# A change to a kernel

A Trainium2 kernel in raw Bass. Each change is traced through the code before it is run; then its result is given, and at the end why.

## The inputs

From the reference program:

~~~python
D_MODEL = 1024
BATCH = 1
SEQ = 512
DEPTH = 2
DEC_BATCH = 8
DEC_SEQ = 16
PAST_LEN = 512
CHUNK = 64
N_EVEN = (DEPTH + 1) // 2
N_ODD = DEPTH // 2
HEAD_DIM = 64
MIX_WIDTH = D_MODEL
FOX_WIDTH = MIX_WIDTH // 2
FOX_HEADS = FOX_WIDTH // HEAD_DIM
RW_WIDTH = MIX_WIDTH - FOX_WIDTH
RW_HEADS = RW_WIDTH // HEAD_DIM
W_LORA = 64
A_LORA = 64
G_LORA = 128
FOX_COLS = 3 * FOX_WIDTH + FOX_HEADS
RW_OFF_W = 3 * RW_WIDTH
RW_OFF_A = RW_OFF_W + W_LORA
RW_OFF_G = RW_OFF_A + A_LORA
RW_COLS = RW_OFF_G + G_LORA
EVEN_IN = FOX_COLS + RW_COLS
Q_BLOCK = 128
GM_CHUNK = 128
GM_GROUPS = 8
GM_WIDTH = D_MODEL
GM_GDIM = GM_WIDTH // GM_GROUPS
D_FF = 2816
FFN_RES_SCALE = 0.5
RMS_EPS = 1e-6
LN_EPS = 1e-5
GN_EPS = 64e-5
kernel_name = 'fox_rwkv7_gmlp_streaming_step'
~~~

The reference program's inputs, by name, type and shape:

~~~text
x_prompt: float32 [1, 512, 1024]
x_sample: float32 [8, 16, 1024]
cache_fox_k: float32 [1, 8, 512, 8, 64]
cache_fox_v: float32 [1, 8, 512, 8, 64]
cache_fox_logf: float32 [1, 8, 512, 8]
state_rwkv: float32 [1, 8, 8, 64, 64]
state_rwkv_shift: float32 [1, 8, 1, 1792]
norm_g: float32 [2, 6, 1024]
ffn_w_in: float32 [2, 2, 1024, 5632]
ffn_w_out: float32 [2, 2, 2816, 1024]
even_w_in: float32 [1, 1024, 3336]
fox_bf: float32 [1, 8]
rw_mu: float32 [1, 1792]
rw_w0: float32 [1, 512]
rw_w2: float32 [1, 64, 512]
rw_a0: float32 [1, 512]
rw_a2: float32 [1, 64, 512]
rw_g2: float32 [1, 128, 512]
rw_kk: float32 [1, 512]
rw_ka: float32 [1, 512]
rw_rk: float32 [1, 8, 64]
rw_ln_g: float32 [1, 512]
rw_ln_b: float32 [1, 512]
even_w_out: float32 [1, 1024, 1024]
gm_w_in: float32 [1, 1024, 2048]
gm_ln_g: float32 [1, 1024]
gm_ln_b: float32 [1, 1024]
gm_w_s: float32 [1, 8, 128, 128]
gm_b_s: float32 [1, 8, 128]
gm_w_out: float32 [1, 1024, 1024]
~~~

## The kernel

This version passes the check below. Parts that the changes do not touch are left out, as marked.

~~~python
import math
from contextlib import ExitStack
import concourse.bass as bass
from concourse import mybir
F32 = mybir.dt.float32
F32R = mybir.dt.float32r
ALU = mybir.AluOpType
ACT = mybir.ActivationFunctionType
AX = mybir.AxisListType.X
P = 128
D = 1024
KD = D // P
SEQ = 512
NSEQ, NEW = 8, 16
TT = SEQ // P + NSEQ * NEW // P
TOK = TT * P
HALF = TOK // 2
# ... lines 18 to 20 left out
OUT_N = D // 512
FOXH, HEAD = 8, 64
# ... lines 23 to 27 left out
EVEN_BANKS = (4, 5, 6, 7, 0)
ODD_BANKS = (1, 2, 3, 4, 5)
# ... lines 30 to 36 left out
def columns(table):
    at, out = 0, {}
# ... lines 39 to 95 left out
def step_counts(steps):
    at, n = {}, 0
# ... lines 98 to 106 left out
def before(stage, what):
    total = 0
    for name, counts in STAGES.items():
        if name == stage:
            return total
        total += counts[what]
    raise KeyError(stage)
def build(nc, io):
    ctx = ExitStack()
    with ctx:
        def sb(name, shape, dt=F32):
            return ctx.enter_context(nc.sbuf_tensor(name, shape, dt))
        def sem(name):
            return ctx.enter_context(nc.semaphore(name))
        x = sb("x", [P, TT, D])
# ... lines 122 to 127 stand in the diff
                                        for n in ("state_raw", "streams_state"))
        pair_hi = [sb(f"pair_hi{i}", [P, KD, P], F32R) for i in range(2)]
        pair_lo = [sb(f"pair_lo{i}", [P, KD, P], F32R) for i in range(2)]
        row_raw = [sb(f"row_raw{i}", [P, 512]) for i in range(2)]
        with ExitStack() as unsplit:
            reset_p, reset_s, lt_odd, t9 = (unsplit.enter_context(nc.sbuf_tensor(n, [P, 512], F32))[:, :]
                                            for n in ("reset_p", "reset_s", "lt_odd", "rk"))
        row_hi = [sb(f"row_hi{i}", [P, 512], F32R) for i in range(2)]
        row_lo = [sb(f"row_lo{i}", [P, 512], F32R) for i in range(2)]
# ... lines 137 to 142 left out
        ident = sb("ident", [P, P])
        ones = sb("ones", [P, P])
        warm = sb("warm", [P, 1])
        eps = sb("eps", [P, 4])
        with ExitStack() as ffn:
# ... lines 148 to 151 left out
            for i in range(2, RING):
                row_hi.append(ffn.enter_context(nc.sbuf_tensor(f"row_hi{i}", [P, 512], F32R)))
                row_lo.append(ffn.enter_context(nc.sbuf_tensor(f"row_lo{i}", [P, 512], F32R)))
        with ExitStack() as even:
            def eb(name, shape, dt=F32):
                return even.enter_context(nc.sbuf_tensor(name, shape, dt))
# ... lines 158 to 161 left out
            with ExitStack() as fox:
                def fb(name, shape, dt=F32):
                    return fox.enter_context(nc.sbuf_tensor(name, shape, dt))
# ... lines 165 to 182 left out
            with ExitStack() as wkv:
                def wb(name, shape, dt=F32):
                    return wkv.enter_context(nc.sbuf_tensor(name, shape, dt))
# ... lines 186 to 196 left out
        with ExitStack() as odd:
            def ob(name, shape):
                return odd.enter_context(nc.sbuf_tensor(name, shape, F32))
            u_cols = ob("u_cols", [P, KD, TOK])
            ws, ws_t = ob("ws", [P, KD, P]), ob("ws_t", [P, KD, P])
# ... lines 202 to 208 stand in the diff
        tri_ones, tri_streams, causal = (att[n] for n in ("tri_ones", "tri_streams", "causal"))
        yflat = y[:, :, :].rearrange("p t d -> p (t d)")
        ktok = yflat[:, 0:TT * FOXW].rearrange("p (t c) -> p t c", c=FOXW)
        last_rows = yflat[0:9, 2560:2560 + 14 * P]
        prev = [norm_buf[:, D * i:D * i + 1 + TOK] for i in range(2)]
        c_rows = norm_buf[:, :].rearrange("p (h c) -> p h c", c=SEQ)
# ... lines 215 to 246 left out
        ps = ctx.enter_context(nc.psum_tensor("ps", [P, 8, 512], F32))
# ... lines 248 to 253 left out
        s_pair_read = [sem("gate_read"), sem("up_read")]
        s_hid_hi = sem("hid_hi_written")
        s_hid_lo = sem("hid_lo_written")
        s_row_raw = [sem("row_raw0"), sem("row_raw1")]
        s_row_hi = sem("row_hi_written")
        s_row_lo = sem("row_lo_written")
        s_row_mm = sem("row_products")
        s_out = sem("outputs_summed")
        s_evict = sem("outputs_read")
        s_gpost = sem("g_post_loaded")
        s_gpre = sem("g_pre_loaded")
        s_sq = [sem("post_squares"), sem("pre_squares")]
# ... lines 266 to 285 left out
            "prob_turned", "prob_t_by_act", "prob_t_by_dve", "fox_out", "fox_hi", "fox_lo"))
        s_rwc, s_parl, s_par, s_st = (sem(n) for n in ("rw_loaded", "rw_rows_loaded", "rw_parameters", "states_loaded"))
# ... lines 288 to 295 stand in the diff
        s_sel0, s_sel, s_qb0, s_qkn = (sem(n) for n in ("sel_all_cleared", "sel_all_set", "q_blocks_cleared", "qk_new_set"))
        s_kc = [sem(f"k_cache{i}_loaded") for i in range(2)]
# ... lines 298 to 303 left out
        block = ctx.enter_context(nc.Block())
# ... lines 305 to 310 left out
        def sp_pair(sp, n, src_of):
            for c in range(2):
# ... lines 313 to 320 stand in the diff
            act.activation(pair_hi[c][:, :, :], pair_raw[c][:, :, :], ACT.Copy).then_inc(s_pair_hi[c], 1)
        def dve_split_pair(dve, c, n):
            dve.wait_ge(s_pair_hi[c], n + 1)
            dve.tensor_tensor(pair_lo[c][:, :, :], pair_raw[c][:, :, :], pair_hi[c][:, :, :].bitcast(F32),
                              ALU.subtract).then_inc(s_pair_lo[c], 1)
        def ring(base):
# ... lines 327 to 340 stand in the diff
                pe.wait_ge(s_pair_lo[c], n + 2)
                pe.wait_ge(s_pair_read[c], n + 1)
                for k in range(KD):
                    for w, a in ((pair_hi, act_hi), (pair_hi, act_lo), (pair_lo, act_hi)):
                        for h in range(2):
                            mm = pe.matmul(ps[:, 2 * c + h, 0:HALF], w[c][:, k, :],
                                           a[:, k, h * HALF:(h + 1) * HALF],
                                           start=(k == 0 and w is pair_hi and a is act_hi),
                                           stop=(k == KD - 1 and w is pair_lo))
                mm.then_inc(s_pair_mm[c], 1)
        def pe_first_pair(pe, n, m=None):
            for c in range(2):
                pe.wait_ge(s_pair_lo[c], n + 2)
                pe.wait_ge(s_pair_read[c], n + 1)
            for h in range(2):
                if m is not None:
                    pe.wait_ge(s_alo, 5 * m + (5 if h else 3))
                for c in range(2):
                    for k in range(KD):
                        if m is not None and h == 0 and (c, k) in TURN_AT:
                            pe_turn(pe, m, 3 + c)
                        for w, a in ((pair_hi, act_hi), (pair_hi, act_lo), (pair_lo, act_hi)):
                            mm = pe.matmul(ps[:, 2 * c + h, 0:HALF], w[c][:, k, :],
                                           a[:, k, h * HALF:(h + 1) * HALF],
                                           start=(k == 0 and w is pair_hi and a is act_hi),
                                           stop=(k == KD - 1 and w is pair_lo))
                    if h:
                        mm.then_inc(s_pair_mm[c], 1)
# ... lines 369 to 389 stand in the diff
                    for t in range(TT):
                        if k == 0 and g % 2 == 0 and t == 0:
                            pe.wait_ge(s_evict, (group_base + g) * TT + 1)
                        if k == 0 and g % 2 == 1 and t == 3:
                            pe.wait_ge(s_evict, (group_base + g - 1) * TT + 3)
                        products(g, k, t)
                if by_row < kt:
                    for t in range(TT):
                        for k in range(by_row, kt):
                            if t == 0:
                                pe.wait_ge(s_row_lo, base + g * kt + k + 3)
                            if t >= 2 and k == by_row + 4 and m < NORMS:
                                if t == 2:
                                    pe.wait_ge(s_evict, (group_base + g) * TT + 1)
                                pe_turn(pe, m, t - 2)
                            products(g, k, t)
        def wait_output(eng, g, t, kt, base, group_base):
            if t < TT - 1:
# ... lines 408 to 415 stand in the diff
                    split(i)
                done = until
                for t in range(TT if last or g < groups - 1 else 0):
                    evict(g, t)
        def ffn_counts(stage, c):
            return (before(stage, 0) + c * FF_K, before(stage, 1) + c * (OUT_N * FF_K),
                    before(stage, 1) // 2 + c * (OUT_N * FF_K // 2), before(stage, 2) + c * OUT_N)
        LOAD_AHEAD, SPLIT_AHEAD = 8, 4
        def first_pair_of(stage, c=0):
            n = before(stage, 0) + c * FF_K
            if stage == "even_in":
                src = lambda half: ew_in[:, :, half * P:(half + 1) * P]
            elif stage == "gm_in":
                src = lambda half: gm_in.rearrange("(k p) n -> p k n", p=P)[:, :, half * P:(half + 1) * P]
            else:
                f = int(stage[-1])
                w_in = io["ffn_w_in"][f // 2, f % 2].rearrange("(k p) n -> p k n", p=P)
                src = lambda half: w_in[:, :, c * FF_K * P + half * D_FF:c * FF_K * P + half * D_FF + P]
            return lambda sp: sp_pair(sp, n, src)
# ... lines 435 to 446 left out
        def pe_ffn(pe, f, m, m_next):
            for c in range(FF_CHUNKS):
                n0, r0, _, g0 = ffn_counts(f"ffn{f}", c)
                if c:
                    pe.wait_ge(s_evict, g0 * TT - 1)
# ... lines 452 to 454 left out
                for h in range(2):
                    pe.wait_ge(s_pair_read[h], n0 + FF_K + 1)
# ... lines 457 to 461 left out
        def act_ffn(act, f, m):
            for c in range(FF_CHUNKS):
                n0, r0, h0, g0 = ffn_counts(f"ffn{f}", c)
                def tile(j, last):
                    act.wait_ge(s_pair_mm[0], n0 + j + 2)
                    act.wait_ge(s_pair_read[1], n0 + j + 1)
                    act.activation(silu[:, :, :], wide(0), ACT.Silu).then_inc(s_pair_read[0], 1)
                    if not last:
                        act_split_pair(act, 0, n0 + j + 1)
                    act.wait_ge(s_pair_read[1], n0 + j + 2)
                    act.activation(halves(hid_hi, j), hid[:, :, :], ACT.Copy).then_inc(s_hid_hi, 1)
# ... lines 473 to 485 left out
        def dve_ffn(dve, f):
            for c in range(FF_CHUNKS):
                n0, r0, h0, g0 = ffn_counts(f"ffn{f}", c)
                hb = hid_base(f, c)
                def tile(j, last):
# ... lines 491 to 493 left out
                    dve.wait_ge(s_pair_read[0], n0 + j + 2)
                    dve.wait_ge(s_hid_lo, hb + j + 1)
                    dve.tensor_tensor(hid[:, :, :], silu[:, :, :], wide(2), ALU.mult).then_inc(s_pair_read[1], 1)
                    dve.wait_ge(s_hid_hi, hb + j + 1)
                    dve.tensor_tensor(halves(hid_lo, j), hid[:, :, :], halves(hid_hi, j).bitcast(F32),
                                      ALU.subtract).then_inc(s_hid_lo, 1)
# ... lines 500 to 506 left out
                def split(i):
                    if i > 1:
                        dve_split_row(dve, i, r0)
                    if i == OUT_N * FF_K - SPLIT_AHEAD and (f < 3 or c == 0):
                        split_ahead(dve, dve_split_pair, n0 + FF_K)
                def evict(g, t):
                    wait_output(dve, g, t, FF_K, r0, g0)
                    bank = (ODD_BANKS if g % 2 else EVEN_BANKS)[t]
                    dst = y[:, t, g * 512:(g + 1) * 512]
                    if c == 0:
                        dve.tensor_copy(dst, ps[:, bank, :]).then_inc(s_evict, 1)
                    else:
                        dve.wait_ge(s_evict, g0 * TT + 1)
                        dve.tensor_tensor(dst, dst, ps[:, bank, :], ALU.add).then_inc(s_evict, 1)
# ... lines 521 to 523 left out
        def act_norm_halves(act, m, groups):
            act.activation(warm[:, :], eps[:, 0:1], ACT.Sqrt)
            first = 10 * (m - 1)
            for t in range(TT):
                act.wait_ge(s_evict, (groups - 2) * TT + t + 2)
                if first + t:
                    act.wait_ge(s_sq[0], first + t)
                act.activation(squares[0][:, 0:512], y[:, t, 0:512], ACT.Square,
                               accum_out=stat[:, 0, t:t + 1]).then_inc(s_sq[0], 1)
        def act_root_ahead(act, m, s):
# ... lines 534 to 538 left out
            if n:
                act.wait_ge(s_sq[1], n)
            act.activation(squares[1][:, :], x[:, s, :], ACT.Square,
                           accum_out=stat[:, 3, s:s + 1]).then_inc(s_sq[1], 1)
            act.wait_ge(s_sq[1], n + 1)
            act.activation(stat[:, 4, s:s + 1], stat[:, 3, s:s + 1], ACT.Sqrt, bias=eps[:, 0:1],
                           scale=1 / D).then_inc(s_rt[1], 1)
        def act_turned(act, m, t):
            act.wait_ge(s_tr, 5 * m + t + 1)
            b = TURN_BANKS[t]
            act.activation(act_hi[:, :, t * P:(t + 1) * P],
                           ps[:, b:b + 2, :].rearrange("p a (k c) -> p (a k) c", c=P), ACT.Copy).then_inc(s_ahi, 1)
# ... lines 551 to 560 left out
        def act_norm(act, m, scale, groups):
            first = 10 * (m - 1)
            for s in range(TT):
# ... lines 564 to 572 left out
                act.activation(stat[:, 1, s:s + 1], stat[:, 6, s:s + 1], ACT.Sqrt, bias=stat[:, 7, s:s + 1],
                               scale=1 / D / scale ** 2).then_inc(s_rt[0], 1)
# ... lines 575 to 591 left out
        def dve_turned(dve, m, t):
            dve.wait_ge(s_ahi, 5 * m + t + 1)
            b = TURN_BANKS[t]
            cols = slice(t * P, (t + 1) * P)
# ... lines 596 to 606 left out
        def dve_norm(dve, m, scale, evict):
            dve.wait_ge(s_sq[0], 10 * (m - 1) + TT)
            dve.tensor_scalar(stat[:, 7, :], stat[:, 0, :], 1 / D / scale ** 2, RMS_EPS / scale ** 2,
                              ALU.mult, ALU.add).then_inc(s_bias, 1)
            dve.wait_ge(s_gpost, 16 * m)
            for s in range(TT):
                evict(s)
                if s == TT - 1 and m < NORMS:
                    dve_turned(dve, m, s - 2)
                if s >= 1 and m < NORMS:
                    dve_scaled(dve, m, s - 1)
                n = 5 * (m - 1) + s
                dve.wait_ge(s_sq[0], 10 * (m - 1) + TT + s + 1)
                dve.tensor_tensor(y[:, s, 512:D], y[:, s, 512:D], g_post[:, 512:D], ALU.mult)\
                   .then_inc(s_yg[1], 1)
                dve.wait_ge(s_rt[0], n + 1)
                dve.reciprocal(stat[:, 2, s:s + 1], stat[:, 1, s:s + 1]).then_inc(s_rc[0], 1)
                dve.wait_ge(s_rc[0], n + 1)
                dve.wait_ge(s_yg[0], n + 1)
                dve.wait_ge(s_yg[1], n + 1)
                dve.scalar_tensor_tensor(out=x[:, s, :], in0=y[:, s, :], scalar=stat[:, 2, s:s + 1],
                                         in1=x[:, s, :], op0=ALU.mult, op1=ALU.add).then_inc(s_xnew, 1)
                if 2 <= s < TT - 1 and m < NORMS:
                    dve_turned(dve, m, s - 2)
            if m < NORMS:
                dve_scaled(dve, m, 4)
                dve_turned(dve, m, 3)
                dve_turned(dve, m, 4)
# ... lines 635 to 687 left out
        def pe_even_in(pe):
            n0, r0, g0 = (before("even_in", i) for i in range(3))
# ... lines 690 to 696 left out
            for h in range(2):
                cols = slice(h * HALF, (h + 1) * HALF)
# ... lines 699 to 990 left out
        flat = ps[:, :, :].rearrange("p b c -> p (b c)")
# ... lines 992 to 1199 left out
        def stretch(v, n, c):
            return v.rearrange("p (k o) -> p k o", o=1).broadcast_to([P, n, c])
# ... lines 1202 to 1603 left out
        def pe_rwkv_streams(pe):
# ... lines 1605 to 1675 left out
            for j in range(4):
                bank = (2, 3, 0, 1)[j]
# ... lines 1678 to 1718 left out
        def act_y_affine(act, X, step, name):
            act.wait_ge(s_rwd, V["yn", X])
            for j in range(4):
                ins = act.activation(F4(centred(X)[0])[:, j, :], F4(centred(X)[0])[:, j, :], ACT.Identity, bias=p_lnb[:, j:j + 1],
                                     scale=p_lng[:, j:j + 1])
# ... lines 1724 to 1884 left out
        def dve_rwkv_streams(dve):
# ... lines 1886 to 1906 left out
            def state_add(j):
                bank = (4, 0, 6, 4)[j]
# ... lines 1909 to 1965 left out
        def sp_mixer_out(sp, stage, w, load_next, first=0, last=OUT_N * KD):
            r0 = before(stage, 1)
            for i in range(first, last):
                n, k = i // KD, i % KD
# ... lines 1970 to 1986 stand in the diff
                bank = (ODD_BANKS if g % 2 else EVEN_BANKS)[t]
                dve.tensor_copy(y[:, t, g * 512:(g + 1) * 512], ps[:, bank, :]).then_inc(s_evict, 1)
            def split(i):
# ... lines 1990 to 2001 stand in the diff
            sp.wait_ge(s_evict, g0 * TT + 1)
            with sp.Fori(1, N_GPAIR) as j:
                sp_pair(sp, n0 + j, lambda c: w[:, :, bass.ds(j * 256 + c * P, P)])
            sp.dma_start(ws[:, :, :], io["gm_w_s"][0].rearrange("g t s -> t g s")).then_inc(s_gm, 16)
            sp.wait_ge(s_ws0, 1)
            for b in range(NSEQ):
                at = slice(NEW * b, NEW * b + NEW)
                sp.dma_start(ws_new[at, :, at], io["gm_w_s"][0, :, 0:NEW, 0:NEW].rearrange("g t s -> t g s"))\
                  .then_inc(s_gm, 16)
                sp.dma_start(bs_new[:, :, at], io["gm_b_s"][0:1, :, 0:NEW]).then_inc(s_gm, 16)
            sp.dma_start(bs[:, :, :], io["gm_b_s"][0:1]).then_inc(s_gm, 16)
            sp.dma_start(ln_g[:, :], io["gm_ln_g"].broadcast_to([P, D])).then_inc(s_gm, 16)
# ... lines 2014 to 2050 stand in the diff
                    act.activation(halves(u_cols, 2 * j + c), wide(2 * c), ACT.Gelu).then_inc(s_pair_read[c], 1)
                    if not last:
                        act_split_pair(act, c, n0 + j + 1)
            with act.Fori(0, N_GPAIR - 1) as j:
                tile(j, False)
# ... lines 2056 to 2131 stand in the diff
        stores = []
        @block.sync
        def _(sp):
# ... lines 2135 to 2138 left out
            first_pair_of("ffn0")(sp)
# ... lines 2140 to 2147 left out
            sp_mixer_out(sp, "even_out", io["even_w_out"][0], first_pair_of("ffn1"), 2)
            sp.wait_ge(s_rsp, 32)
            sp.wait_ge(s_store, sum(stores))
            sp_norm_gains(sp, 3)
            sp_ffn(sp, 1, first_pair_of("ffn2"))
            sp_norm_gains(sp, 4)
# ... lines 2154 to 2162 stand in the diff
                sp.wait_ge(s_xnew, 5 * (NORMS - 1) + t + 1)
                if t < TT - 1:
                    store(sp, io["y_prompt"][0, t * P:(t + 1) * P, :], x[:, t, :])
# ... lines 2166 to 2169 left out
        def _(pool):
            pool.memset(ident[:, :], 0.0).then_inc(s_const, 1)
            pool.memset(eps[:, 0:1], RMS_EPS).then_inc(s_const, 1)
# ... lines 2173 to 2175 left out
            pool.memset(eps[:, 1:2], 0.0).then_inc(s_const, 1)
            pool.wait_ge(s_const, 3)
            pool.affine_select(out=ident[:, :], in_=ident[:, :], compare_op=ALU.not_equal, fill=1.0,
                               base=0, pattern=[[-1, P]], channel_multiplier=1).then_inc(s_const, 1)
# ... lines 2180 to 2189 left out
            pool.memset(ws_new[:, :, :], 0.0).then_inc(s_ws0, 1)
# ... lines 2191 to 2193 left out
        def _(act):
            act.sem_inc(s_pair_read[0], 1)
# ... lines 2196 to 2208 left out
            act_mixer_out(act, "even_out", 2)
            act_norm(act, 2, 1, before("ffn1", 2))
            act_ffn(act, 1, 3)
            act_norm(act, 3, 0.5, before("ffn2", 2))
# ... lines 2213 to 2220 stand in the diff
        def _(dve):
            dve.sem_inc(s_pair_lo[0], 1)
            dve.sem_inc(s_pair_lo[1], 1)
            dve.sem_inc(s_pair_read[1], 1)
            dve.sem_inc(s_hid_lo, 1)
            dve.sem_inc(s_row_lo, 2)
            dve.sem_inc(s_evict, 1)
# ... lines 2228 to 2237 left out
            dve_rwkv_streams(dve)
            dve_norm(dve, 2, 1, dve_mixer_out(dve, "even_out"))
# ... lines 2240 to 2246 stand in the diff
            pe.sem_inc(s_pair_mm[0], 1)
            pe.sem_inc(s_pair_mm[1], 1)
# ... lines 2249 to 2264 left out
            pe.wait_ge(s_rwd, V["so3", 4])
            pe_mixer_out(pe, "even_out", 2)
# ... lines 2267 to 2274 stand in the diff
        "rsh_p": (1, 1, 1, 14 * P), "fk_s": (1, NSEQ, NEW, FOXH, HEAD), "fv_s": (1, NSEQ, NEW, FOXH, HEAD),
        "fl_s": (1, NSEQ, NEW, FOXH), "rs_s": (1, NSEQ, FOXH, HEAD, HEAD), "rsh_s": (1, NSEQ, 1, 14 * P),
        "gv_s": (1, NSEQ, NEW, D)}
def att_constants():
# ... lines 2279 to 2281 left out
    c[:, ATT_AT["tri_ones"]] = np.concatenate([s <= t, np.ones((P, 512 - P), bool)], 1)
# ... lines 2283 to 2290 left out
    for name, chunk in (("tril_p", HEAD), ("tril_s", NEW)):
# ... lines 2292 to 2314 left out
    arrays, io = {}, {}
    for name, a in given.items():
        arrays[f"in_{name}_dram"] = a
        io[name] = nc.dram_tensor(f"in_{name}_dram", a.shape, _mybir.dt.from_np(a.dtype), kind="ExternalInput").ap()
    for i, (name, shape) in enumerate(OUTS.items()):
        io[name] = nc.dram_tensor(f"out_{i}_dram", shape, _mybir.dt.float32, kind="ExternalOutput").ap()
# ... lines 2321 to 2323 left out
~~~

## The check

Each version is built for the chip and then run in the instruction-level simulator with its race detector on. The run must end, and the outputs must be finite and agree with the reference within bounds. A version can fail by a data race, a semaphore race, a deadlock, NaN or inf, wrong values, a read of memory that it has not written, or a refusal by the build. The simulator fills memory that was never written with NaN and refuses most reads of bytes that still belong to an earlier tile.

## Change 1, to the kernel above

~~~diff
--- before.py
+++ after.py
@@ -122,6 +122,8 @@
         y = sb("y", [P, TT, D])
         act_hi = sb("act_hi", [P, KD, TOK], F32R)
         act_lo = sb("act_lo", [P, KD, TOK], F32R)
+        with ExitStack() as gated_stage:
+            u_bias = gated_stage.enter_context(nc.sbuf_tensor("u_bias", [P, KD, TOK], F32))
         pair_raw = [sb(f"pair_raw{i}", [P, KD, P]) for i in range(2)]
         with ExitStack() as states:
             state_raw, streams_state = (states.enter_context(nc.sbuf_tensor(n, [P, 4, NSEQ, HEAD], F32))
@@ -202,7 +204,8 @@
             ws_new, ws_new_t = ob("ws_new", [P, KD, P]), ob("ws_new_t", [P, KD, P])
             ln_g, ln_b = ob("ln_g", [P, D]), ob("ln_b", [P, D])
             bs, bs_new = ob("bs", [1, KD, P]), ob("bs_new", [1, KD, P])
-            ln_stat = ob("ln_stat", [P, 6, TT])
+            ln_stat = ob("ln_stat", [P, 7, TT])
+            gain_cols = ob("gain_cols", [P, KD])
         gated = [xn[i].rearrange("p (g t) -> p g t", t=P) for i in range(2)]
         f_rows = xn_buf[0:FOXH, 0:TOK]
         att = {n: att_const[:, ATT_AT[n]] for n in ATT}
@@ -288,8 +291,10 @@
         s_rwd, s_rwa, s_rwe, s_rwp = (sem(f"rw_{n}_steps") for n in ("dve", "act", "pe", "pool"))
         s_gm, s_ws0, s_wt, s_wt_read = (sem(n) for n in (
             "spatial_loaded", "ws_new_cleared", "spatial_turned", "spatial_read"))
-        s_mean, s_vsq, s_vroot, s_vinv, s_vgain, s_v, s_new_v = (sem(n) for n in (
-            "v_mean", "v_squares", "v_root", "v_inverse", "v_times_gain", "v_normalised", "new_v_stored"))
+        s_mean, s_vsq, s_vroot, s_vinv, s_offset, s_v, s_v_gain, s_v_new, s_new_v = (sem(n) for n in (
+            "v_mean", "v_squares", "v_root", "v_inverse", "v_offset", "v_normalised", "new_v_times_gain", "new_v_done",
+            "new_v_stored"))
+        s_early, s_ub, s_ug, s_gu = (sem(n) for n in ("early_rows_loaded", "u_times_bias", "u_times_gain", "gain_part"))
         s_spatial, s_gated, s_ghi, s_glo = (sem(n) for n in ("spatial_products", "gated", "gated_hi", "gated_lo"))
         s_f_read, s_fall, s_call, s_callr = (sem(n) for n in (
             "f_rows_copied", "f_all_loaded", "c_all_summed", "c_all_read"))
@@ -313,8 +318,12 @@
                 sp.wait_ge(s_pair_lo[c], n + 1)
                 sp.dma_start(pair_raw[c][:, :, :], src_of(c)).then_inc(s_pair_raw[c], 16)
         def sp_row(sp, i, base, half_base, src):
-            sp.wait_ge(s_row_lo, base + i + 1)
+            if early(i, base) is not None:
+                return
+            sp.wait_ge(s_row_lo, base + (i - 3 if 6 <= i < 8 and base in early_rows else i + 1))
             sp.dma_start(row_raw[i % 2][:, :], src).then_inc(s_row_raw[i % 2], 16)
+        def early(i, base):
+            return early_rows[base][i - 2] if base in early_rows and 2 <= i < 6 else None
         def act_split_pair(act, c, n):
             act.wait_ge(s_pair_raw[c], (n + 1) * 16)
             act.wait_ge(s_pair_mm[c], n + 1)
@@ -327,14 +336,24 @@
             return 2 if base == before("even_in", 1) else RING
         def act_split_row(act, i, base, half_base):
             n = ring(base)
-            act.wait_ge(s_row_raw[i % 2], (half_base + i // 2 + 1) * 16)
+            raw = early(i, base)
+            if raw is None:
+                raw = row_raw[i % 2][:, :]
+                act.wait_ge(s_row_raw[i % 2], (half_base + i // 2 + 1) * 16)
+                if i < 2 and base in early_rows:
+                    act.sem_inc(s_row_raw[i], 32)
+            elif i == 2:
+                act.wait_ge(s_early, 16 * 4)
             if base + i >= n:
                 act.wait_ge(s_row_mm, base + max(0, i - n + 1))
-            act.activation(row_hi[i % n][:, :], row_raw[i % 2][:, :], ACT.Copy).then_inc(s_row_hi, 1)
+            act.activation(row_hi[i % n][:, :], raw, ACT.Copy).then_inc(s_row_hi, 1)
         def dve_split_row(dve, i, base):
             n = ring(base)
             dve.wait_ge(s_row_hi, base + i + 1)
-            dve.tensor_tensor(row_lo[i % n][:, :], row_raw[i % 2][:, :], row_hi[i % n][:, :].bitcast(F32),
+            raw = early(i, base)
+            if raw is None:
+                raw = row_raw[i % 2][:, :]
+            dve.tensor_tensor(row_lo[i % n][:, :], raw, row_hi[i % n][:, :].bitcast(F32),
                               ALU.subtract).then_inc(s_row_lo, 1)
         def pe_pair(pe, n):
             for c in range(2):
@@ -369,21 +388,23 @@
         def split_ahead(eng, split, n):
             for c in range(2):
                 split(eng, c, n)
-        def pe_rows(pe, kt, groups, base, group_base, left_hi, left_lo, left_ready, m=None):
+        def row_products(pe, kt, base, left_hi, left_lo, g, k, t):
+            i, bank = g * kt + k, (ODD_BANKS if g % 2 else EVEN_BANKS)[t]
+            n = ring(base)
+            for w, a in ((row_hi, left_hi), (row_hi, left_lo), (row_lo, left_hi)):
+                mm = pe.matmul(ps[:, bank, :], a[:, k, t * P:(t + 1) * P], w[i % n][:, :],
+                               start=(k == 0 and w is row_hi and a is left_hi),
+                               stop=(k == kt - 1 and w is row_lo))
+            if t == TT - 1:
+                mm.then_inc(s_row_mm, 1)
+            elif k == kt - 1:
+                mm.then_inc(s_out, 1)
+        def pe_rows(pe, kt, groups, base, group_base, left_hi, left_lo, left_ready, m=None, first=0):
             def products(g, k, t):
-                i, bank = g * kt + k, (ODD_BANKS if g % 2 else EVEN_BANKS)[t]
-                n = ring(base)
-                for w, a in ((row_hi, left_hi), (row_hi, left_lo), (row_lo, left_hi)):
-                    mm = pe.matmul(ps[:, bank, :], a[:, k, t * P:(t + 1) * P], w[i % n][:, :],
-                                   start=(k == 0 and w is row_hi and a is left_hi),
-                                   stop=(k == kt - 1 and w is row_lo))
-                if t == TT - 1:
-                    mm.then_inc(s_row_mm, 1)
-                elif k == kt - 1:
-                    mm.then_inc(s_out, 1)
+                row_products(pe, kt, base, left_hi, left_lo, g, k, t)
             for g in range(groups):
                 by_row = kt - TAIL if m is not None and g == groups - 1 else kt
-                for k in range(by_row):
+                for k in range(first if g == 0 else 0, by_row):
                     pe.wait_ge(s_row_lo, base + g * kt + k + 3)
                     if g == 0:
                         left_ready(k)
@@ -408,8 +429,8 @@
                 eng.wait_ge(s_out, (group_base + g) * (TT - 1) + t + 1)
             else:
                 eng.wait_ge(s_row_mm, base + (g + 1) * kt)
-        def splits_and_outputs(kt, groups, split, evict, last=True):
-            done = 0
+        def splits_and_outputs(kt, groups, split, evict, last=True, first=0):
+            done = first
             for g in range(groups):
                 until = min((g + 1) * kt + 2, groups * kt)
                 for i in range(done, until):
@@ -1970,17 +1991,17 @@
                 if i == OUT_N * KD - LOAD_AHEAD:
                     load_next(sp)
                 sp_row(sp, i, r0, r0 // 2, w[k * P:(k + 1) * P, n * 512:(n + 1) * 512])
-        def pe_mixer_out(pe, stage, m):
-            pe_rows(pe, KD, OUT_N, before(stage, 1), before(stage, 2), act_hi, act_lo, lambda k: None, m)
-        def act_mixer_out(act, stage, m):
+        def pe_mixer_out(pe, stage, m, first=0):
+            pe_rows(pe, KD, OUT_N, before(stage, 1), before(stage, 2), act_hi, act_lo, lambda k: None, m, first)
+        def act_mixer_out(act, stage, m, first=0):
             r0 = before(stage, 1)
-            for i in range(OUT_N * KD):
+            for i in range(first, OUT_N * KD):
                 act_split_row(act, i, r0, r0 // 2)
                 if i == KD + 3:
                     act_norm_halves(act, m, before(stage, 2) + OUT_N)
                 if i == OUT_N * KD - SPLIT_AHEAD:
                     split_ahead(act, act_split_pair, before(stage, 0))
-        def dve_mixer_out(dve, stage):
+        def dve_mixer_out(dve, stage, first=0):
             r0, g0 = before(stage, 1), before(stage, 2)
             def evict(g, t):
                 wait_output(dve, g, t, KD, r0, g0)
@@ -1990,12 +2011,17 @@
                 dve_split_row(dve, i, r0)
                 if i == OUT_N * KD - SPLIT_AHEAD:
                     split_ahead(dve, dve_split_pair, before(stage, 0))
-            splits_and_outputs(KD, OUT_N, split, evict, last=False)
+            splits_and_outputs(KD, OUT_N, split, evict, last=False, first=first)
             return lambda t: evict(OUT_N - 1, t)
         N_GPAIR = STAGES["gm_in"][0]
         GROUPS = D // P
+        HEAD_ROWS, AHEAD = 5, 7
+        FIRST, SECOND = range(0, 3), range(3, TT)
         spatial_loads = 4 + 2 * NSEQ
         gm_in = io["gm_w_in"][0]
+        early_rows = {before("gm_out", 1): [a[:, :, :].rearrange("p k c -> p (k c)")[:, 512 * h:512 * h + 512]
+                                            for a in (ws, ws_new) for h in range(2)]}
+        v_new = u_cols[:, :, :].rearrange("p k c -> p (k c)")[:, 0:D]
         def sp_gmlp(sp):
             n0, r0, g0 = (before("gm_in", i) for i in range(3))
             w = gm_in.rearrange("(k p) n -> p k n", p=P)
@@ -2014,37 +2040,107 @@
             sp.dma_start(ln_b[:, :], io["gm_ln_b"].broadcast_to([P, D])).then_inc(s_gm, 16)
             for i in range(OUT_N * KD):
                 n, k = i // KD, i % KD
+                if i == 13:
+                    sp.wait_ge(s_wt, 3)
+                    for e, raw in enumerate(early_rows[before("gm_out", 1)], 2):
+                        sp.dma_start(raw, io["gm_w_out"][0][e * P:(e + 1) * P, 0:512]).then_inc(s_early, 16)
                 sp_row(sp, i, r0, r0 // 2, gm_in[k * P:(k + 1) * P, D + n * 512:D + (n + 1) * 512])
+        def sp_new_v_and_first_pair(sp):
+            sp.wait_ge(s_v_new, 1)
+            sp.dma_start(io["gv_s"][0].rearrange("s t d -> (s t) d"), v_new).then_inc(s_new_v, 16)
+            sp.wait_ge(s_glo, TT)
+            first_pair_of("ffn3")(sp)
+        def spatial_of(t):
+            return (ws_t, bs) if t < TT - 1 else (ws_new_t, bs_new)
+        SPATIAL_BANK = (6, 0, 2, 0, 2)
         def pe_gmlp(pe):
             n0, r0, g0 = (before("gm_in", i) for i in range(3))
+            r1, g1 = before("gm_out", 1), before("gm_out", 2)
             pe_first_pair(pe, n0, 4)
             with pe.Fori(1, N_GPAIR) as j:
                 pe_pair(pe, n0 + j)
-            pe.wait_ge(s_gm, 16 * spatial_loads)
-            for g in range(GROUPS):
-                pe.transpose(ps[:, 4 + g // 4, g % 4 * P:(g % 4 + 1) * P], ws[:, g, :], ident[:, :])
-                mm = pe.transpose(ps[:, 6 + g // 4, g % 4 * P:(g % 4 + 1) * P], ws_new[:, g, :], ident[:, :])
-            mm.then_inc(s_wt, 1)
-            for h in range(2):
-                pe.wait_ge(s_pair_read[h], n0 + N_GPAIR + 1)
-            pe.wait_ge(s_wt_read, 4)
-            pe_rows(pe, KD, OUT_N, r0, g0, act_hi, act_lo, lambda k: None)
-            pe.wait_ge(s_evict, (g0 + OUT_N) * TT + 1)
+            def turn_spatial(w, bank, groups):
+                for n, g in enumerate(groups):
+                    mm = pe.transpose(ps[:, bank + n // 4, n % 4 * P:(n % 4 + 1) * P], w[:, g, :], ident[:, :])
+                return mm
+            def bias_of(t, banks):
+                w, b = spatial_of(t)
+                for i, bank in enumerate(banks):
+                    pe.matmul(ps[:, bank, :], ones[0:1, :], b[0:1, 4 * i:4 * i + 4, :].rearrange("o g t -> o (g t)"),
+                              start=True, stop=False)
+                    for g in range(4 * i, 4 * i + 4):
+                        mm = pe.matmul(ps[:, bank, g % 4 * P:(g % 4 + 1) * P], ln_b[:, g * P:(g + 1) * P], w[:, g, :],
+                                       start=False, stop=(g % 4 == 3))
+                mm.then_inc(s_wt, 1)
+            def prepare(k):
+                if k == 0:
+                    pe.wait_ge(s_gm, 16 * spatial_loads)
+                    turn_spatial(ws, 1, range(GROUPS)).then_inc(s_wt, 1)
+                elif k == 1:
+                    turn_spatial(ws_new, 3, range(4)).then_inc(s_wt, 1)
+                elif k == 2:
+                    pe.wait_ge(s_wt_read, 3)
+                    turn_spatial(ws_new, 1, range(4, GROUPS))
+                    for g in range(GROUPS):
+                        mm = pe.matmul(ps[:, 2, g:g + 1], ln_g[0:1, g * P:(g + 1) * P], ones[0:1, 0:1],
+                                       start=True, stop=True)
+                    mm.then_inc(s_wt, 1)
+                elif k == 3:
+                    pe.wait_ge(s_wt_read, 6)
+                    bias_of(0, (2, 3))
+                elif k == 5:
+                    pe.wait_ge(s_ub, 1)
+                    bias_of(TT - 1, (1, 2))
+            def spatial(t):
+                w, b = spatial_of(t)
+                pe.wait_ge(s_v, t + 1)
+                if t >= 3:
+                    pe.wait_ge(s_gated, t - 1)
+                for g in range(GROUPS):
+                    mm = pe.matmul(ps[:, SPATIAL_BANK[t] + g // 4, g % 4 * P:(g % 4 + 1) * P],
+                                   y[:, t, g * P:(g + 1) * P], w[:, g, :], start=True, stop=True)
+                mm.then_inc(s_spatial, 1)
+            def v_products(g, k, t):
+                row_products(pe, KD, r0, act_hi, act_lo, g, k, t)
+            for k in range(KD):
+                pe.wait_ge(s_row_lo, r0 + k + 3)
+                for t in range(TT):
+                    if k == 0 and t == 0:
+                        pe.wait_ge(s_evict, g0 * TT + 1)
+                    if k == 0 and t == TT - 1:
+                        for h in range(2):
+                            pe.wait_ge(s_pair_read[h], n0 + N_GPAIR + 1)
+                    v_products(0, k, t)
+                prepare(k)
+            pe.wait_ge(s_row_lo, r0 + KD + 3)
+            pe.wait_ge(s_ub, 4)
             for t in range(TT):
-                w, b = (ws_t, bs) if t < TT - 1 else (ws_new_t, bs_new)
-                pe.wait_ge(s_v, t + 1)
-                if t >= 4:
-                    pe.wait_ge(s_gated, t - 3)
-                for g in range(GROUPS):
-                    bank = t % 4 * 2 + g // 4
-                    if g % 4 == 0:
-                        pe.matmul(ps[:, bank, :], ones[0:1, :], b[0:1, g:g + 4, :].rearrange("o g t -> o (g t)"),
-                                  start=True, stop=False)
-                    mm = pe.matmul(ps[:, bank, g % 4 * P:(g % 4 + 1) * P], y[:, t, g * P:(g + 1) * P], w[:, g, :],
-                                   start=False, stop=(g % 4 == 3))
-                mm.then_inc(s_spatial, 1)
+                if t == 3:
+                    pe.wait_ge(s_evict, g0 * TT + 3)
+                v_products(1, 0, t)
+            for t in range(TT):
+                for k in range(1, KD):
+                    if t == 0:
+                        pe.wait_ge(s_row_lo, r0 + KD + k + 3)
+                    if t == TT - 1 and k == 4:
+                        spatial(0)
+                    v_products(1, k, t)
+            spatial(1)
+            spatial(2)
+            for t in range(TT):
+                pe.wait_ge(s_glo, t + 1)
+                for k in range(HEAD_ROWS):
+                    if t == 0:
+                        if k == 0:
+                            pe.wait_ge(s_evict, g1 * TT + 1)
+                        if k == HEAD_ROWS - 1:
+                            spatial(3)
+                            spatial(4)
+                        pe.wait_ge(s_row_lo, r1 + k + 3)
+                    row_products(pe, KD, r1, act_hi, act_lo, 0, k, t)
         def act_gmlp(act):
             n0, r0, g0 = (before("gm_in", i) for i in range(3))
+            r1 = before("gm_out", 1)
             def tile(j, last):
                 for c in range(2):
                     act.wait_ge(s_pair_mm[c], n0 + j + 2)
@@ -2056,76 +2152,158 @@
             act_split_row(act, 0, r0, r0 // 2)
             act_split_row(act, 1, r0, r0 // 2)
             tile(N_GPAIR - 1, True)
-            def split(i):
-                if i > 1:
-                    act_split_row(act, i, r0, r0 // 2)
             def evict(g, t):
                 wait_output(act, g, t, KD, r0, g0)
                 act.activation(y[:, t, g * 512:(g + 1) * 512], ps[:, (ODD_BANKS if g % 2 else EVEN_BANKS)[t], :],
                                ACT.Gelu, accum_out=ln_stat[:, g, t:t + 1]).then_inc(s_evict, 1)
-            splits_and_outputs(KD, OUT_N, split, evict)
-            act.wait_ge(s_sq[0], 10 * 4)
-            for t in range(TT):
+            def square(t):
                 act.wait_ge(s_mean, t + 1)
                 if t:
                     act.wait_ge(s_vsq, t)
                 act.activation(squares[0], y[:, t, :], ACT.Square, bias=ln_stat[:, 2, t:t + 1],
                                accum_out=ln_stat[:, 3, t:t + 1]).then_inc(s_vsq, 1)
-            act.wait_ge(s_vsq, TT)
-            act.activation(ln_stat[:, 4, :], ln_stat[:, 3, :], ACT.Sqrt, bias=eps[:, 3:4], scale=1 / D)\
-               .then_inc(s_vroot, 1)
-            for t in range(TT):
+            def root(tiles):
+                act.wait_ge(s_vsq, tiles[-1] + 1)
+                act.activation(ln_stat[:, 4, tiles[0]:tiles[-1] + 1], ln_stat[:, 3, tiles[0]:tiles[-1] + 1], ACT.Sqrt,
+                               bias=eps[:, 3:4], scale=1 / D).then_inc(s_vroot, 1)
+            def normalise(t):
+                act.wait_ge(s_offset, 1 if t in FIRST else 2)
+                act.activation(y[:, t, :], y[:, t, :], ACT.Identity, bias=ln_stat[:, 6, t:t + 1],
+                               scale=ln_stat[:, 5, t:t + 1]).then_inc(s_v, 1)
+            def out_row(i):
+                act_split_row(act, i, r1, r1 // 2)
+            def hi(t):
                 act.wait_ge(s_gated, t + 1)
                 act.activation(act_hi[:, :, t * P:(t + 1) * P], gated[t % 2], ACT.Copy).then_inc(s_ghi, 1)
+            for i in range(2, KD + 5):
+                act_split_row(act, i, r0, r0 // 2)
+            for t in range(TT):
+                evict(0, t)
+            for i in range(KD + 5, 2 * KD):
+                act_split_row(act, i, r0, r0 // 2)
+            act.wait_ge(s_sq[0], 10 * 4)
+            for t in FIRST:
+                evict(1, t)
+                square(t)
+            root(FIRST)
+            for t in FIRST:
+                normalise(t)
+            evict(1, 3)
+            square(3)
+            evict(1, 4)
+            out_row(0)
+            hi(0)
+            square(4)
+            root(SECOND)
+            out_row(1)
+            normalise(3)
+            hi(1)
+            normalise(4)
+            out_row(2)
+            out_row(3)
+            out_row(4)
+            hi(2)
+            hi(3)
+            hi(4)
+            out_row(5)
+            out_row(6)
         def dve_gmlp(dve):
             n0, r0, g0 = (before("gm_in", i) for i in range(3))
+            r1 = before("gm_out", 1)
             with dve.Fori(0, N_GPAIR - 1) as j:
                 dve_split_pair(dve, 0, n0 + j + 1)
                 dve_split_pair(dve, 1, n0 + j + 1)
-            dve_split_row(dve, 0, r0)
-            dve_split_row(dve, 1, r0)
+            def rows(*which):
+                for i in which:
+                    dve_split_row(dve, i, r0)
+            def out_rows(*which):
+                for i in which:
+                    dve_split_row(dve, i, r1)
+            rows(0, 1)
             dve.memset(ws_t[64:P, :, 0:64], 0.0).then_inc(s_wt_read, 1)
             dve.wait_ge(s_wt, 1)
-            chunk = ps[:, 4:6, :].rearrange("p a (g t) -> p (a g) t", g=4)
+            chunk = ps[:, 1:3, :].rearrange("p a (g t) -> p (a g) t", g=4)
             dve.tensor_copy(ws_t[0:64, :, :], chunk[0:64, :, :]).then_inc(s_wt_read, 1)
             dve.tensor_copy(ws_t[64:P, :, 64:P], chunk[64:P, :, 64:P]).then_inc(s_wt_read, 1)
-            dve.tensor_copy(ws_new_t[:, :, :], ps[:, 6:8, :].rearrange("p a (g t) -> p (a g) t", g=4))\
-               .then_inc(s_wt_read, 1)
-            for i in range(2, OUT_N * KD):
-                dve_split_row(dve, i, r0)
+            rows(2, 3)
+            dve.wait_ge(s_wt, 2)
+            dve.tensor_copy(ws_new_t[:, 0:4, :], ps[:, 3, :].rearrange("p (g t) -> p g t", g=4)).then_inc(s_wt_read, 1)
+            rows(4)
+            dve.wait_ge(s_wt, 3)
+            dve.tensor_copy(ws_new_t[:, 4:8, :], ps[:, 1, :].rearrange("p (g t) -> p g t", g=4)).then_inc(s_wt_read, 1)
+            dve.tensor_copy(gain_cols[:, :], ps[:, 2, 0:GROUPS]).then_inc(s_wt_read, 1)
+            rows(5, 6)
+            def by_tile(a, i):
+                return a[:, 4 * i:4 * i + 4, 0:SEQ].rearrange("p g (n t) -> p g n t", n=TT - 1)
+            dve.wait_ge(s_wt, 4)
+            for i, bank in enumerate((2, 3)):
+                bias = ps[:, bank, :].rearrange("p (g n t) -> p g n t", g=4, n=1).broadcast_to([P, 4, TT - 1, P])
+                dve.tensor_tensor(by_tile(u_bias, i), by_tile(u_cols, i), bias, ALU.mult).then_inc(s_ub, 1)
+                rows(7 + i)
+            dve.wait_ge(s_wt, 5)
+            for i, bank in enumerate((1, 2)):
+                dve.tensor_tensor(u_bias[:, 4 * i:4 * i + 4, SEQ:TOK], u_cols[:, 4 * i:4 * i + 4, SEQ:TOK],
+                                  ps[:, bank, :].rearrange("p (g t) -> p g t", g=4), ALU.mult).then_inc(s_ub, 1)
+            rows(9)
+            dve.wait_ge(s_wt_read, 6)
+            dve.wait_ge(s_ub, 4)
             for t in range(TT):
+                cols = slice(t * P, (t + 1) * P)
+                dve.tensor_tensor(u_cols[:, :, cols], u_cols[:, :, cols], stretch(gain_cols[:, :], KD, P), ALU.mult)\
+                   .then_inc(s_ug, 1)
+                rows(10 + t)
+            rows(15)
+            def mean(t):
                 dve.wait_ge(s_evict, (g0 + 1) * TT + t + 2)
                 dve.tensor_scalar(ln_stat[:, 2, t:t + 1], ln_stat[:, 0, t:t + 1], ln_stat[:, 1, t:t + 1], -1 / D,
                                   ALU.add, ALU.mult).then_inc(s_mean, 1)
-            dve.wait_ge(s_vroot, 1)
-            dve.wait_ge(s_mean, TT)
-            dve.reciprocal(ln_stat[:, 5, :], ln_stat[:, 4, :]).then_inc(s_vinv, 1)
-            dve.wait_ge(s_gm, 16 * spatial_loads)
-            dve.wait_ge(s_vinv, 1)
-            for s in range(TT + 2):
-                if s < TT:
-                    v = y[:, s, :]
-                    dve.scalar_tensor_tensor(out=v, in0=v, scalar=ln_stat[:, 2, s:s + 1], in1=ln_g[:, :],
-                                             op0=ALU.add, op1=ALU.mult).then_inc(s_vgain, 1)
-                    dve.wait_ge(s_vgain, s + 1)
-                    dve.scalar_tensor_tensor(out=v, in0=v, scalar=ln_stat[:, 5, s:s + 1], in1=ln_b[:, :],
-                                             op0=ALU.mult, op1=ALU.add).then_inc(s_v, 1)
-                if 0 <= s - 1 < TT:
-                    t = s - 1
-                    dve.wait_ge(s_spatial, t + 1)
-                    if t >= 2:
-                        dve.wait_ge(s_glo, t - 1)
-                    dve.tensor_tensor(gated[t % 2], u_cols[:, :, t * P:(t + 1) * P],
-                                      flat[:, t % 4 * 1024:t % 4 * 1024 + 1024].rearrange("p (g t) -> p g t", g=GROUPS),
-                                      ALU.mult).then_inc(s_gated, 1)
-                if 0 <= s - 2 < TT:
-                    t = s - 2
-                    dve.wait_ge(s_ghi, t + 1)
-                    cols = slice(t * P, (t + 1) * P)
-                    dve.tensor_tensor(act_lo[:, :, cols], gated[t % 2], act_hi[:, :, cols].bitcast(F32),
-                                      ALU.subtract).then_inc(s_glo, 1)
-            dve.wait_ge(s_glo, TT)
-            dve.wait_ge(s_new_v, 16)
+            def inverse(n, tiles):
+                at = slice(tiles[0], tiles[-1] + 1)
+                dve.wait_ge(s_vroot, n + 1)
+                dve.reciprocal(ln_stat[:, 5, at], ln_stat[:, 4, at]).then_inc(s_vinv, 1)
+                dve.wait_ge(s_mean, tiles[-1] + 1)
+                dve.wait_ge(s_vinv, n + 1)
+                dve.tensor_tensor(ln_stat[:, 6, at], ln_stat[:, 2, at], ln_stat[:, 5, at], ALU.mult).then_inc(s_offset, 1)
+            def gate_tile(t):
+                cols = slice(t * P, (t + 1) * P)
+                dve.wait_ge(s_spatial, t + 1)
+                dve.wait_ge(s_ug, t + 1)
+                if t >= 2:
+                    dve.wait_ge(s_glo, t - 1)
+                dve.tensor_tensor(gated[t % 2], u_cols[:, :, cols],
+                                  flat[:, SPATIAL_BANK[t] * 512:SPATIAL_BANK[t] * 512 + 1024]
+                                  .rearrange("p (g t) -> p g t", g=GROUPS), ALU.mult).then_inc(s_gu, 1)
+                dve.wait_ge(s_gu, t + 1)
+                dve.tensor_tensor(gated[t % 2], gated[t % 2], u_bias[:, :, cols], ALU.add).then_inc(s_gated, 1)
+            def lo(t):
+                cols = slice(t * P, (t + 1) * P)
+                dve.wait_ge(s_ghi, t + 1)
+                dve.tensor_tensor(act_lo[:, :, cols], gated[t % 2], act_hi[:, :, cols].bitcast(F32),
+                                  ALU.subtract).then_inc(s_glo, 1)
+            for t in FIRST:
+                mean(t)
+            inverse(0, FIRST)
+            mean(3)
+            gate_tile(0)
+            mean(4)
+            out_rows(0)
+            gate_tile(1)
+            lo(0)
+            inverse(1, SECOND)
+            out_rows(1, 2, 3, 4)
+            lo(1)
+            gate_tile(2)
+            gate_tile(3)
+            lo(2)
+            gate_tile(4)
+            lo(3)
+            lo(4)
+            out_rows(5)
+            dve.wait_ge(s_v, TT)
+            dve.tensor_tensor(v_new, y[:, TT - 1, :], ln_g[:, :], ALU.mult).then_inc(s_v_gain, 1)
+            dve.wait_ge(s_v_gain, 1)
+            dve.tensor_tensor(v_new, v_new, ln_b[:, :], ALU.add).then_inc(s_v_new, 1)
+            out_rows(6)
         def store(sp, dst, src):
             sp.dma_start(dst, src).then_inc(s_store, 16)
             stores.append(16)
@@ -2154,9 +2332,7 @@
             sp_ffn(sp, 2, first_pair_of("gm_in"))
             sp_norm_gains(sp, 5)
             sp_gmlp(sp)
-            sp.wait_ge(s_v, TT)
-            sp.dma_start(io["gv_s"][0].rearrange("s t d -> (s t) d"), y[:, TT - 1, :]).then_inc(s_new_v, 16)
-            sp_mixer_out(sp, "gm_out", io["gm_w_out"][0], first_pair_of("ffn3"))
+            sp_mixer_out(sp, "gm_out", io["gm_w_out"][0], sp_new_v_and_first_pair)
             sp_norm_gains(sp, 6)
             sp_ffn(sp, 3, lambda sp: None)
             for t in range(TT):
@@ -2213,8 +2389,9 @@
             act_ffn(act, 2, 4)
             act_norm(act, 4, 0.5, before("gm_in", 2))
             act_gmlp(act)
-            act_mixer_out(act, "gm_out", 5)
+            act_mixer_out(act, "gm_out", 5, AHEAD)
             act_norm(act, 5, 1, before("ffn3", 2))
+            act.wait_ge(s_new_v, 16)
             act_ffn(act, 3, 6)
             act_norm(act, 6, 0.5, before("end", 2))
         @block.vector
@@ -2240,7 +2417,8 @@
             dve_norm(dve, 3, 0.5, dve_ffn(dve, 1))
             dve_norm(dve, 4, 0.5, dve_ffn(dve, 2))
             dve_gmlp(dve)
-            dve_norm(dve, 5, 1, dve_mixer_out(dve, "gm_out"))
+            dve_norm(dve, 5, 1, dve_mixer_out(dve, "gm_out", AHEAD))
+            dve.wait_ge(s_new_v, 16)
             dve_norm(dve, 6, 0.5, dve_ffn(dve, 3))
         @block.tensor
         def _(pe):
@@ -2267,8 +2445,7 @@
             pe_ffn(pe, 1, 2, 3)
             pe_ffn(pe, 2, 3, 4)
             pe_gmlp(pe)
-            pe.wait_ge(s_glo, TT)
-            pe_mixer_out(pe, "gm_out", 5)
+            pe_mixer_out(pe, "gm_out", 5, HEAD_ROWS)
             pe_ffn(pe, 3, 5, 6)
 OUTS = {"y_prompt": (1, SEQ, D), "y_sample": (NSEQ, NEW, D), "fk_p": (1, 1, SEQ, FOXH, HEAD),
         "fv_p": (1, 1, SEQ, FOXH, HEAD), "fl_p": (1, 1, SEQ, FOXH), "rs_p": (1, 1, FOXH, HEAD, HEAD),
~~~

### Trace

1. Hunks in order.
- `u_bias` is [P, 8, 640] F32, 20480 bytes, in a stack that closes before `pair_raw`. `ln_stat` grows to 7 rows and `gain_cols` is added.
- Semaphores: `s_vgain` goes; `s_offset`, `s_v_gain`, `s_v_new`, `s_early`, `s_ub`, `s_ug`, `s_gu` come.
- `sp_row`, `act_split_row` and `dve_split_row` take rows 2..5 of gm_out from `ws` and `ws_new`.
- `row_products` is factored out; `first` is added to the rows and mixer helpers.
- `sp_gmlp` and `sp_new_v_and_first_pair`: early loads at i == 13, and the gv_s store from `v_new`, the first 1024 elements of `u_cols`.
- `pe_gmlp`, `act_gmlp`, `dve_gmlp`: new order, with banks 1-3 for preparation and `SPATIAL_BANK = (6, 0, 2, 0, 2)`.
- Block bodies: waits on `s_new_v` move to Act and DVE before ffn3; PE starts gm_out at k = 5.

2. Is `u_bias` overwritten or overwriting? It lies over `pair_raw` (8192), then `pair_hi` (8192), then 4096 bytes of `pair_lo`. The first write follows `dve.wait_ge(s_wt, 4)`, signalled by PE after k=3, behind every pair product of gm_in, and the Trainium skill's TensorE page says matmuls complete in program order. The splits that read `pair_raw` precede those products. The next write is ffn3's first pair, issued after `sp.wait_ge(s_glo, TT)`, and `lo(4)` follows every `gate_tile`. Columns 0:512 and 512:640 are all written. Ordered at both ends.

3. Odd-stage space: `ln_stat` grows by 20 bytes and `gain_cols` takes 32. The ffn buffers under it are left out, so no total can be formed; the growth is small.

4. Row counts in gm_out. `s_row_lo` begins at 2, so row j done gives r1+j+3. Row 0 waits r1+1 (row 14 of gm_in), row 1 r1+2. Row 6 waits r1+3, row 0 done; row 7 waits r1+4, row 1 done; row 8 waits r1+9, row 6 done. `s_row_raw[0]` after row 0 is (h+1)*16; `act.sem_inc(s_row_raw[i], 32)` makes it h+3 units; row 6 makes h+4, which is what i=6 awaits. Could the DMA's increment mix with the sem_inc? Row 6 is issued only after row 0's low part, which follows row 0's activation, behind the sem_inc in Act's stream. Ordered, and the stage totals stay at 8 units per parity.

5. Early loads: `sp.wait_ge(s_wt, 3)` means all transposes of `ws` and `ws_new` are complete. Four DMAs give 64, and Act waits `16 * 4` at i=2. By i=13 SP has already waited for row 10, which DVE splits after its wait on `s_wt` 3, so no cycle arises.

6. Preparation banks. The g=0 products use 4, 5, 6, 7, 0; bank 0 follows both `s_pair_read` waits, which also free 1-3. k=0: `ws` into 1, 2. k=1: `ws_new` 0..3 into 3. k=2 waits `s_wt_read` 3 (memset and two copies), then uses 1 and 2. DVE's next copies make it 4, 5, 6. k=3 waits 6, then banks 2, 3. k=5 waits `s_ub` 1 (bank 2 read), then 1, 2. g=1 opens 1, 2, 3 after `s_ub` 4. No bank has two users. The bias group starts once over 512 columns and then accumulates; the gain columns are single start/stop products, so cleared bits harm nothing.

7. DVE against that: rows 0,1; `s_wt` 1; rows 2,3; `s_wt` 2; row 4; `s_wt` 3; rows 5,6; `s_wt` 4; rows 7,8; `s_wt` 5. PE needs only row k before each signal, so k=5 needs row 5. No cycle.

8. Does the ring suffice? Act splits rows up to 12 before any g=0 eviction; row 12 needs row 12-RING done, at most row 7, so RING >= 5. In g=1 after k=0, PE needs rows 9..15 at t=0, and row 15 waits for row 15-RING, at most row 8: RING >= 7. RING is on a left-out line. `k == by_row + 4` implies TAIL >= 5, hence RING >= 5 in the passing code. The 7-row split with k=0 apart, and `AHEAD` = 7, fit a ring of 7. This remains the principal open risk.

9. g=1 onward. t=3 uses bank 4 after `s_evict` g0*TT+3, two evictions, which frees bank 5 too. `spatial(0)` at t=4, k=4 needs `s_v` 1. That needs Act `evict(1, 0..2)`, the squares and `root(FIRST)`, and DVE means after row 15; outputs t=0..2 are already signalled. It writes 6, 7, evicted before `normalise(0)`. `spatial(1)` takes 0, 1 and `spatial(2)` takes 2, 3, all evicted before `normalise`.

10. Cross order of Act and DVE. DVE `mean(3)` needs `evict(1, 3)`; `gate_tile(0)` needs `spatial(0)`; `mean(4)` needs t=4. Act `hi(0)` needs `gate_tile(0)`; `square(4)` needs `mean(4)`. DVE `out_rows(0)`, `gate_tile(1)`, `lo(0)`, `inverse(1)` meet Act `out_row(0)`, `hi(0)`, `root(SECOND)`. Then `gate_tile(2)` needs `spatial(2)` and `s_glo` 1. PE head t=0 needs `s_glo` 1 and rows 0..4, which DVE splits before `gate_tile(3)`. `spatial(3)` waits gated 2, `spatial(4)` gated 3; both come before `gate_tile(3)`. `hi(2..4)` and `lo(2..4)` alternate without a cycle.

11. Head banks 4, 5, 6, 7, 0 follow `s_evict` g1*TT+1 and `s_glo` t+1. Bank 6 was read by `gate_tile(0)`; bank 0 at t=4 needs `s_glo` 5, after `gate_tile(3)`. gm_out g=1 uses 1, 2, 3 after all tiles are gated. `act_hi` is rewritten by `hi(0)` only after `out_row(0)` waits `s_row_mm` r1, all of gm_in.

12. SP at i=8 waits `s_v_new`, given after row 5 on DVE; Act's row 6 was loaded earlier. No wait depends on row 8. Act and DVE both wait `s_new_v` before ffn3 writes over `u_cols`.

13. Values: the offset is (-mean)*inverse, and `normalise` gives v*inverse+offset. Gate: u*gain*(W v) + u*(W b + bs). `u_bias` is taken before u is scaled, guarded by `s_ub` 4. The gain is laid out per partition by the N=1 products. `v_new` = v*ln_g + ln_b, as before. `ln_b` is the same on every partition, so the contraction over s is right.

14. Legality: each tensor_tensor has one PSUM input at most. `by_tile` has three free dims, and the DVE operand page gives tensor_tensor three 3-D patterns. `i` is a Python integer wherever `row_raw[i % 2]` is indexed, so `6 <= i < 8` is a plain comparison.

15. `squares[0]` is now written at tiles 3 and 4 while DVE writes `gated[0]` in `xn`. The definition of `squares` is left out, so separation of the two cannot be shown from the printed lines. No printed line puts them together.

16. Weighing: no fault followed to failure. The riskiest new access is `u_bias` over the pair buffers, closed by `dve.wait_ge(s_wt, 4)` and `sp.wait_ge(s_glo, TT)`. The remaining doubt is a ring below 7 (deadlock) and the unseen place of `squares`. The forecast is a pass.

Verdict before the run: it passes the check (chance of passing: 80 in 100).

### Result

The version passed the check. It also gave the right result on a Trainium2 chip.

## Why change 1 passed

A near version failed with a data race:

~~~text
RaceCondition: Single-core race (core 0)
WRITE(row_raw0) without proper synchronization with prior op READ(row_raw0) which is DVE instruction #1135, but this WRITE is only synchronized with DVE instructions through #1133. The current op is SDMA packets on HWDGE queue of SP (qSPDynamicHW) engines 0,1,2,3,4,5,6,7,8,9,10,11,12,13,14,15 (#443 on engine 0).
Prior Instruction I-5803 : DVE TensorTensor wait:S[row_hi_written]>=171 out=[dt.float32r@row_lo0_set:[[512, 128], [1, 512]]] in=[dt.float32@row_raw0_set:[[512, 128], [1, 512]], dt.float32@row_hi0_set:[[512, 128], [1, 512]]] op=AluOpType.subtract  update:S[row_lo_written]++1
[cut]
~~~

From that version to this one:

~~~diff
--- before.py
+++ after.py
@@ -319,7 +319,7 @@
                 sp.dma_start(pair_raw[c][:, :, :], src_of(c)).then_inc(s_pair_raw[c], 16)
         def sp_row(sp, i, base, half_base, src):
-            if early(i, base):
+            if early(i, base) is not None:
                 return
-            sp.wait_ge(s_row_lo, base + (i - 3 if i < 8 and early(2, base) else i + 1))
+            sp.wait_ge(s_row_lo, base + (i - 3 if 6 <= i < 8 and base in early_rows else i + 1))
             sp.dma_start(row_raw[i % 2][:, :], src).then_inc(s_row_raw[i % 2], 16)
         def early(i, base):
@@ -341,5 +341,5 @@
                 raw = row_raw[i % 2][:, :]
                 act.wait_ge(s_row_raw[i % 2], (half_base + i // 2 + 1) * 16)
-                if i < 2 and early(2, base):
+                if i < 2 and base in early_rows:
                     act.sem_inc(s_row_raw[i], 32)
             elif i == 2:
~~~

The easiest place to break is the hand-over of `row_raw` from the last gm_in rows to the first gm_out rows. `s_row_lo` starts at 2, so row j of a stage is split at base+j+3. With `6 <= i < 8`, rows 0 and 1 keep the wait `base + i + 1`, which is r1+1 and r1+2: gm_in rows 14 and 15 are split. Rows 6 and 7 wait r1+3 and r1+4: rows 0 and 1 are split, the last users of the two buffers, since rows 2 to 5 read `ws` and `ws_new`.

The near version tested `i < 8 and early(2, base)`, so row 0 waited only for r1-3. SP's strongest earlier wait, for gm_in row 15, was r0+16, which is row 13. DVE issues `rows(13)`, the last `s_ug` product and `rows(14)` in turn. That matches "only synchronized" through #1133 while #1135 still reads `row_raw0`; the row numbers are inferred from this order. Row 1 had the same fault against row 15, not run. The changed test for `sem_inc` appears equivalent. The deciding rule, that a DMA overwrite needs proper synchronization with the last engine instruction that reads the buffer, comes from the message. The passing kernel had `sp.wait_ge(s_row_lo, base + i + 1)` for every row.

The trace in hindsight. The forecast was right. Step 4 decided it: "Row 0 waits r1+1 (row 14 of gm_in)" and row 6 at r1+3 recount correctly, and it reached the exact lines where the near version failed.

Step 7 is false in "PE needs only row k before each signal": `prepare` also waits `s_gm`, `s_wt_read` 3 and 6, and `s_ub` 1. Step 12 is false in "No wait depends on row 8": DVE's split of it and PE's products do; only the path to `s_v_new` and `s_glo` does not. Step 15 is false for tile 4: `square(4)` follows `hi(0)`, which waits for `gate_tile(0)`, and `gate_tile(2)` follows `inverse(1, SECOND)`, which waits for the root after `square(4)`, so no DVE write of `gated[0]` runs beside it. Only `square(3)` can run beside such a write.

Step 8 rested on the left-out `RING`, step 15 on the left-out `squares`. The pass shows no deadlock from the ring, and no race over `squares` was reported; the supporting remark about `AHEAD` was a guess.

To carry over. When a buffer-reuse wait is relaxed because some rows bypass the shared buffers, recompute the wait for every row index, above all the first rows after a stage boundary, and name the last reader each one covers.
